# Building the relative-position bias table from one per-distance matmul, a DRAM round trip and a partition-reversing matmul

A Trainium2 kernel in raw Bass, reviewed for correctness before it was run.

## The reference

~~~python
import math
import jax, jax.numpy as jnp
from jax import lax
import numpy as np
D_MODEL = 2048
BATCH = 1
SEQ = 256
DEPTH = 2
HEAD_DIM = 128
N_HEADS = D_MODEL // HEAD_DIM
H_DIFF = N_HEADS // 4
H_FOX = (N_HEADS - H_DIFF) // 2
H_DIL = N_HEADS - H_FOX - H_DIFF
DIFF_QK_DIM = HEAD_DIM // 2
DIFF_V_DIM = HEAD_DIM
DIL_PATTERNS = ((128, 1), (512, 4), (2048, 16))
Q_BLOCK = 128
NUM_BUCKETS = 32
MAX_DISTANCE = 2048
D_FF = 4 * D_MODEL
N_MOD = 6
RMS_EPS = 1e-6
FOX_QKV = 3 * H_FOX * HEAD_DIM
DIL_QKV = 3 * H_DIL * HEAD_DIM
DIFF_QK = 4 * H_DIFF * DIFF_QK_DIM
DIFF_V = H_DIFF * DIFF_V_DIM
P_IN = FOX_QKV + H_FOX + DIL_QKV + DIFF_QK + DIFF_V
SPLIT_IDX = [FOX_QKV, FOX_QKV + H_FOX, FOX_QKV + H_FOX + DIL_QKV, FOX_QKV + H_FOX + DIL_QKV + DIFF_QK]
kernel_name = "hybrid_fox_dilated_diff_adaln"
def rmsnorm(x, g):
    x32 = x.astype(jnp.float32)
    y = x32 * lax.rsqrt(jnp.mean(x32 * x32, axis=-1, keepdims=True) + RMS_EPS)
    return (y * g.astype(jnp.float32)).astype(x.dtype)
def t5_bucket(dist):
    max_exact = NUM_BUCKETS // 2
    n = jnp.maximum(dist, 0)
    nf = jnp.maximum(n, 1).astype(jnp.float32)
    large = max_exact + (jnp.log(nf / max_exact) / math.log(MAX_DISTANCE / max_exact)
                         * (NUM_BUCKETS - max_exact)).astype(jnp.int32)
    large = jnp.minimum(large, NUM_BUCKETS - 1)
    return jnp.where(n < max_exact, n, large)
def to_heads(a, h):
    b, s, _ = a.shape
    return a.reshape(b, s, h, -1).transpose(0, 2, 1, 3)
def from_heads(a):
    b, h, s, dh = a.shape
    return a.transpose(0, 2, 1, 3).reshape(b, s, h * dh)
def fox_attention(q, k, v, log_f):
    B, H, S, dh = q.shape
    nb = S // Q_BLOCK
    scale = dh ** -0.5
    F = jnp.cumsum(log_f.astype(jnp.float32), axis=-1)
    qb = q.reshape(B, H, nb, Q_BLOCK, dh).transpose(2, 0, 1, 3, 4)
    Fb = F.reshape(B, H, nb, Q_BLOCK).transpose(2, 0, 1, 3)
    kpos = jnp.arange(S)
    def block(args):
        q_i, F_i, i = args
        qpos = i * Q_BLOCK + jnp.arange(Q_BLOCK)
        s = jnp.einsum('bhqd,bhkd->bhqk', q_i, k).astype(jnp.float32) * scale
        s = s + (F_i[..., :, None] - F[..., None, :])
        s = jnp.where(kpos[None, :] <= qpos[:, None], s, -jnp.inf)
        p = jax.nn.softmax(s, axis=-1)
        return jnp.einsum('bhqk,bhkd->bhqd', p.astype(v.dtype), v)
    o = lax.map(block, (qb, Fb, jnp.arange(nb)))
    return o.transpose(1, 2, 0, 3, 4).reshape(B, H, S, dh)
def dilated_branch(q, k, v, rel_table, window, dilation):
    B, H, S, dh = q.shape
    d = dilation
    blk = window // d
    L = S // d
    nb = -(-L // blk)
    Lp = nb * blk
    scale = dh ** -0.5
    def regroup(a):
        return a.reshape(B, H, L, d, dh).transpose(0, 1, 3, 2, 4)
    qs = jnp.pad(regroup(q), ((0, 0), (0, 0), (0, 0), (0, Lp - L), (0, 0))).reshape(B, H, d, nb, blk, dh)
    def windows(a):
        ap = jnp.pad(regroup(a), ((0, 0), (0, 0), (0, 0), (blk, Lp - L), (0, 0))).reshape(B, H, d, nb + 1, blk, dh)
        return jnp.concatenate([ap[:, :, :, :-1], ap[:, :, :, 1:]], axis=-2)
    kw, vw = windows(k), windows(v)
    qi = jnp.arange(blk)[:, None]
    ki = jnp.arange(2 * blk)[None, :]
    dist = blk + qi - ki
    key_idx = (jnp.arange(nb) * blk - blk)[:, None, None] + ki[None]
    valid = (dist >= 0) & (dist <= blk) & (key_idx >= 0)
    bias = rel_table[t5_bucket(dist * d)].transpose(2, 0, 1).astype(jnp.float32)
    s = jnp.einsum('bhrnqe,bhrnke->bhrnqk', qs, kw).astype(jnp.float32) * scale
    s = s + bias[None, :, None, None]
    s = jnp.where(valid, s, -jnp.inf)
    m = jnp.max(s, axis=-1, keepdims=True)
    e = jnp.exp(s - m)
    den = jnp.sum(e, axis=-1)
    o = jnp.einsum('bhrnqk,bhrnke->bhrnqe', (e / den[..., None]).astype(v.dtype), vw)
    lse = m[..., 0] + jnp.log(den)
    o = o.reshape(B, H, d, Lp, dh)[:, :, :, :L].transpose(0, 1, 3, 2, 4).reshape(B, H, S, dh)
    lse = lse.reshape(B, H, d, Lp)[..., :L].transpose(0, 1, 3, 2).reshape(B, H, S)
    return o, lse
def dilated_attention(q, k, v, rel_table):
    outs, lses = [], []
    for window, dilation in DIL_PATTERNS:
        o, lse = dilated_branch(q, k, v, rel_table, window, dilation)
        outs.append(o)
        lses.append(lse)
    w = jax.nn.softmax(jnp.stack(lses), axis=0)
    return jnp.einsum('pbhs,pbhsd->bhsd', w.astype(q.dtype), jnp.stack(outs))
def diff_attention(q, k, v, lam, rel_table):
    B, H, _, S, dqk = q.shape
    dv = v.shape[-1]
    nb = S // Q_BLOCK
    scale = dqk ** -0.5
    qb = q.reshape(B, H, 2, nb, Q_BLOCK, dqk).transpose(3, 0, 1, 2, 4, 5)
    kpos = jnp.arange(S)
    def block(args):
        q_i, i = args
        qpos = i * Q_BLOCK + jnp.arange(Q_BLOCK)
        dist = qpos[:, None] - kpos[None, :]
        bias = rel_table[t5_bucket(dist)].transpose(2, 0, 1).astype(jnp.float32)
        s = jnp.einsum('bhmqd,bhmkd->bhmqk', q_i, k).astype(jnp.float32) * scale
        s = s + bias[None, :, None]
        s = jnp.where(dist >= 0, s, -jnp.inf)
        p = jax.nn.softmax(s, axis=-1)
        a = p[:, :, 0] - lam * p[:, :, 1]
        return jnp.einsum('bhqk,bhkd->bhqd', a.astype(v.dtype), v)
    o = lax.map(block, (qb, jnp.arange(nb)))
    return o.transpose(1, 2, 0, 3, 4).reshape(B, H, S, dv)
def hybrid_mixer(h, w_in, b_forget, lam_q1, lam_k1, lam_q2, lam_k2, subln_g, w_out, rel_table, layer_idx):
    B, S, _ = h.shape
    proj = h @ w_in
    fox_qkv, f_logit, dil_qkv, diff_qk, diff_v = jnp.split(proj, SPLIT_IDX, axis=-1)
    qa, ka, va = [to_heads(t, H_FOX) for t in jnp.split(fox_qkv, 3, axis=-1)]
    log_f = jax.nn.log_sigmoid((f_logit + b_forget).astype(jnp.float32)).transpose(0, 2, 1)
    o_a = fox_attention(qa, ka, va, log_f)
    qb, kb, vb = [to_heads(t, H_DIL) for t in jnp.split(dil_qkv, 3, axis=-1)]
    o_b = dilated_attention(qb, kb, vb, rel_table[:, :H_DIL])
    qc, kc = [t.reshape(B, S, H_DIFF, 2, DIFF_QK_DIM).transpose(0, 2, 3, 1, 4)
              for t in jnp.split(diff_qk, 2, axis=-1)]
    vc = to_heads(diff_v, H_DIFF)
    lam_init = 0.8 - 0.6 * math.exp(-0.3 * layer_idx)
    lam = (jnp.exp(jnp.sum(lam_q1.astype(jnp.float32) * lam_k1.astype(jnp.float32)))
           - jnp.exp(jnp.sum(lam_q2.astype(jnp.float32) * lam_k2.astype(jnp.float32))) + lam_init)
    o_c = diff_attention(qc, kc, vc, lam, rel_table[:, H_DIL:])
    o_c = rmsnorm(o_c, subln_g) * (1.0 - lam_init)
    y = jnp.concatenate([from_heads(o_a), from_heads(o_b), from_heads(o_c)], axis=-1)
    return y @ w_out
def squared_relu_mlp(h, w1, w2):
    return jnp.square(jax.nn.relu(h @ w1)) @ w2
def setup_inputs(seed: int = 0) -> dict:
    key = jax.random.key(seed)
    ks = jax.random.split(key, 18)
    f32 = jnp.float32
    nrm = lambda k, shape, s: jax.random.normal(k, shape, f32) * s
    return {
        "x": nrm(ks[0], (BATCH, SEQ, D_MODEL), 1.0),
        "c": nrm(ks[1], (BATCH, D_MODEL), 1.0),
        "w_ada": nrm(ks[2], (DEPTH, D_MODEL, N_MOD * D_MODEL), 0.5 * D_MODEL ** -0.5),
        "b_ada": nrm(ks[3], (DEPTH, N_MOD * D_MODEL), 0.02),
        "norm1_g": 1.0 + nrm(ks[4], (DEPTH, D_MODEL), 0.05),
        "w_in": nrm(ks[5], (DEPTH, D_MODEL, P_IN), D_MODEL ** -0.5),
        "b_forget": 2.0 + nrm(ks[6], (DEPTH, H_FOX), 0.5),
        "lambda_q1": nrm(ks[7], (DEPTH, DIFF_QK_DIM), 0.1),
        "lambda_k1": nrm(ks[8], (DEPTH, DIFF_QK_DIM), 0.1),
        "lambda_q2": nrm(ks[9], (DEPTH, DIFF_QK_DIM), 0.1),
        "lambda_k2": nrm(ks[10], (DEPTH, DIFF_QK_DIM), 0.1),
        "diff_subln_g": 1.0 + nrm(ks[11], (DEPTH, DIFF_V_DIM), 0.05),
        "w_out": nrm(ks[12], (DEPTH, D_MODEL, D_MODEL), D_MODEL ** -0.5),
        "norm2_g": 1.0 + nrm(ks[13], (DEPTH, D_MODEL), 0.05),
        "w_mlp1": nrm(ks[14], (DEPTH, D_MODEL, D_FF), D_MODEL ** -0.5),
        "w_mlp2": nrm(ks[15], (DEPTH, D_FF, D_MODEL), D_FF ** -0.5),
        "rel_table": nrm(ks[16], (NUM_BUCKETS, H_DIL + H_DIFF), 0.5),
        "final_norm_g": 1.0 + nrm(ks[17], (D_MODEL,), 0.05),
    }
def reference(x, c, w_ada, b_ada, norm1_g, w_in, b_forget, lambda_q1, lambda_k1, lambda_q2, lambda_k2,
              diff_subln_g, w_out, norm2_g, w_mlp1, w_mlp2, rel_table, final_norm_g):
    for l in range(DEPTH):
        mod = c @ w_ada[l] + b_ada[l]
        sh1, sc1, g1, sh2, sc2, g2 = [m[:, None, :] for m in jnp.split(mod, N_MOD, axis=-1)]
        h = rmsnorm(x, norm1_g[l]) * (1.0 + sc1) + sh1
        x = x + g1 * hybrid_mixer(h, w_in[l], b_forget[l], lambda_q1[l], lambda_k1[l], lambda_q2[l],
                                  lambda_k2[l], diff_subln_g[l], w_out[l], rel_table, l)
        h = rmsnorm(x, norm2_g[l]) * (1.0 + sc2) + sh2
        x = x + g2 * squared_relu_mlp(h, w_mlp1[l], w_mlp2[l])
    return rmsnorm(x, final_norm_g)
_drawn_inputs = setup_inputs
def setup_inputs(seed=0):
    import zlib
    import numpy as np
    out = dict(_drawn_inputs(seed))
    spreads = {}
    factors = {'lambda_q1': 3.587,
     'lambda_k1': 5.643,
     'lambda_q2': 8.0,
     'lambda_k2': 7.144,
     'diff_subln_g': 4.45}
    for name, (base, spread) in spreads.items():
        noise = np.random.default_rng([zlib.crc32(name.encode()), seed]).standard_normal(out[name].shape)
        drawn = base * np.exp(spread * noise) if base else spread * noise
        out[name] = __import__('jax').numpy.asarray(drawn.astype(out[name].dtype))
    for name, factor in factors.items():
        out[name] = (out[name] * factor).astype(out[name].dtype)
    return out
~~~

## The kernel before

This version passed the check below.

Parts that the change does not touch are left out, as marked.

~~~python
from contextlib import ExitStack
import math
import numpy as np
import concourse.bass as bass
from concourse import mybir
F32 = mybir.dt.float32
F32R = mybir.dt.float32r
ALU = mybir.AluOpType
ACT = mybir.ActivationFunctionType
AX_X = mybir.AxisListType.X
P = 128
D = 2048
S = 256
DEPTH = 2
TB = S // P
KT = D // P
HD = 128
H_FOX, H_DIL, H_DIFF = 6, 6, 4
DQK = 64
D_FF = 4 * D
N_MOD = 6
EPS = 1e-6
BIG = 1e30
TOP = 3e38
NB = H_DIL + H_DIFF
NUM_BUCKETS, MAX_DISTANCE = 32, 2048
N = 512
CH = 8
RING = 4
GROUPS = 48
FF0 = 16
PART = 1024
PAIRS = 8
COL_FOX = 0
COL_F = 3 * H_FOX * HD
COL_DIL = COL_F + H_FOX
COL_DIFF = COL_DIL + 3 * H_DIL * HD
PAIR_A, PAIR_B, PAIR_T = 0, 2, 4
B_T, B_Y, B_M = 4, 6, 7
TILES_0, TILES_1 = [1] * 8, [2] * 4 + [0] * 4
TILES_B = [[1] * 6 + [0] * 2, [1] * 6 + [0] * 2, [1] * 4 + [0] * 4]
TILES_11 = [1] * 6 + [0] * 2
TILES_OUT = [1] * 10 + [0] * 6 + [1] * 8 + [2] * 4 + [0] * 4
TILES_GATE2, TILES_NEXT = [1, 0, 1, 0] + [0] * 4, [1] * 4 + [0] * 4
START_TILES = 64
OWN_TILES = 128
PARTS = (START_TILES + OWN_TILES) // 16 * DEPTH
OUT_ORDER = ([(j, k) for j in (0, 1) for k in range(6)] + [(j, k) for j in (0, 1) for k in (6, 7)]
             + [(j, k) for j in (2, 3) for k in range(CH)])
def lam_init(layer):
    return 0.8 - 0.6 * math.exp(-0.3 * layer)
def shape_constants():
    dist = np.arange(-(P - 1), 2 * P)
    n = np.maximum(dist, 0)
    half = NUM_BUCKETS // 2
    nf = np.maximum(n, 1).astype(np.float32)
    scaled = np.log(nf / np.float32(half)) / np.float32(math.log(MAX_DISTANCE / half)) * np.float32(NUM_BUCKETS - half)
    large = np.minimum(half + scaled.astype(np.int32), NUM_BUCKETS - 1)
    bucket = np.where(n < half, n, large)
    count = (dist <= 128).astype(int) + (dist % 4 == 0) + (dist % 16 == 0)
    count = np.where(dist >= 0, count, 0)
    hot = np.zeros((NUM_BUCKETS + 2, len(dist)), np.float32)
    hot[bucket, np.arange(len(dist))] = 1
    hot[NUM_BUCKETS] = np.where(count > 0, np.log(np.maximum(count, 1)), -BIG)
    hot[NUM_BUCKETS + 1] = np.where(dist >= 0, 0, -BIG)
    kinds = np.zeros((2, NB), np.float32)
    kinds[0, :H_DIL] = 1
    kinds[1, H_DIL:] = 1
    p = np.arange(P)
    causal = np.zeros((P, S), np.float32)
    causal[:, P:] = np.where(p[None, :] <= p[:, None], 0, -BIG)
    tri = (p[:, None] <= p[None, :]).astype(np.float32)
    return {"hot": hot, "kinds": kinds, "causal": causal, "tri": tri, "ident": np.eye(P, dtype=np.float32)}
def trunk(nc, x, c, w_ada, b_ada, norm1_g, w_in, b_forget, lambda_q1, lambda_k1, lambda_q2, lambda_k2,
          diff_subln_g, w_out, norm2_g, w_mlp1, w_mlp2, rel_table, final_norm_g,
          hot, kinds, causal, tri, ident, out):
    with ExitStack() as ctx:
        ctx.enter_context(nc.allow_non_contiguous_dma(reason="w_in's forget columns, broadcasts"))
        def sb(name, shape, dt=F32):
            return ctx.enter_context(nc.sbuf_tensor(name, shape, dt))
        def sem(name):
            return ctx.enter_context(nc.semaphore(name))
        x_res = sb("x_res", [P, TB, D])
        h_hi, h_lo = sb("h_hi", [P, KT, S], F32R), sb("h_lo", [P, KT, S], F32R)
        u_hi, u_lo = sb("u_hi", [P, KT, S], F32R), sb("u_lo", [P, KT, S], F32R)
        gate = sb("gate", [P, D])
        ada_raw = sb("ada_raw", [P, 4, PART])
        ada_acc = sb("ada_acc", [P, 2, PART])
        w_raw = sb("w_raw", [P, RING, 2, N])
        w_hi, w_lo = sb("w_hi", [P, RING, 2, N], F32R), sb("w_lo", [P, RING, 2, N], F32R)
        area = sb("area", [P, 7168])
        bias = sb("bias", [P, NB, S])
        ident_sb, tri_sb = sb("ident_sb", [P, P]), sb("tri_sb", [P, P])
        causal_sb = sb("causal_sb", [P, S])
# ... lines 95 to 108 left out
        ps = ctx.enter_context(nc.psum_tensor("ps", [P, 8, 512], F32))
        qkv = area[:, 0:3072].rearrange("p (g t n) -> p g t n", g=3, t=TB)
        q_t, k_t = area[:, 3072:3584], area[:, 3584:4096]
        z = area[:, 4096:5632].rearrange("p (m n) -> p m n", n=384)
        f_row = area[:, 5376:5632]
        f_one = area[:, 4864:5376].rearrange("p (a n) -> p a n", a=2)
        pair_bias = f_one
        p_t = area[:, 5632:6400].rearrange("p (a n) -> p a n", a=2)
        y32 = area[:, 6400:6912]
        mlp_acc = area[:, 0:4096].rearrange("p (t n) -> p t n", t=TB)
        u_tok = area[:, 4096:5120].rearrange("p (t n) -> p t n", t=TB)
        u32 = area[:, 5120:6144].rearrange("p (b n) -> p b n", b=2)
        gated = area[:, 0:1024].rearrange("p (t n) -> p t n", t=TB)
        squares = area[:, 1024:2560], area[:, 2560:3072]
        xn = area[:, 4096:6144].rearrange("p (b t n) -> p b t n", b=2, t=TB)
        h32 = area[:, 6144:7168].rearrange("p (b n) -> p b n", b=2)
        final_g = ada_acc[:, :, :].rearrange("p s n -> p (s n)")
        hot_sb = area[0:34, 0:383]
        rows_sb = area[0:80, 512:640]
        table_sb = area[0:34, 640:650]
        lam_sb = area[:, 1024:1536].rearrange("p (a l d) -> p a l d", a=4, l=DEPTH)
        lam_junk = area[:, 1536:1792].rearrange("p (a d) -> p a d", a=4)
        w_landed = [sem(f"w_landed{s}") for s in range(RING)]
        w_rounded = sem("w_rounded")
        w_split = sem("w_split")
        w_used = sem("w_used")
        a_landed = [sem(f"a_landed{s}") for s in range(4)]
        a_done = sem("a_done")
        acc_zeroed = sem("acc_zeroed")
        acc_bias = [sem(f"acc_bias{s}") for s in range(2)]
        mod_summed = sem("mod_summed")
        mod_out = sem("mod_out")
        out_act = sem("out_act")
        out_dve = sem("out_dve")
        gated_done = sem("gated_done")
        x_first = sem("x_first")
        sq_done = sem("sq_done")
# ... lines 146 to 148 left out
        xt_done = sem("xt_done")
        h32_done, h_rounded, h_split = sem("h32_done"), sem("h_rounded"), sem("h_split")
        wf_landed, wf_rounded, wf_split = sem("wf_landed"), sem("wf_rounded"), sem("wf_split")
        f_logits, f_x, f_a, f_e, f_l, f_min, f_log = (sem(k) for k in (
            "f_logits", "f_x", "f_a", "f_e", "f_l", "f_min", "f_log"))
        f_sums, f_copied, f_masked = sem("f_sums"), sem("f_copied"), sem("f_masked")
        qk_turned, qk_copied = sem("qk_turned"), sem("qk_copied")
        scored, z_done, exp_done, rden_done, rlam_done, first_scaled, p_done = (sem(k) for k in (
            "scored", "z_done", "exp_done", "rden_done", "rlam_done", "first_scaled", "p_done"))
        p_turned, p_copied, y_done, y_hi, y_lo = (sem(k) for k in ("p_turned", "p_copied", "y_done", "y_hi", "y_lo"))
        ysq_done, yms_done, yrs_done, yn_done, yn_turned, y32_done = (sem(k) for k in (
            "ysq_done", "yms_done", "yrs_done", "yn_done", "yn_turned", "y32_done"))
        relu_done, relu_turned, u32_done, u_rounded, u_split = (sem(k) for k in (
            "relu_done", "relu_turned", "u32_done", "u_rounded", "u_split"))
        acc_clear, acc_gated, acc_added = sem("acc_clear"), sem("acc_gated"), sem("acc_added")
        s_const, s_rows, s_x, s_lam, s_small, s_fin = (sem(k) for k in (
            "s_const", "s_rows", "s_x", "s_lam", "s_small", "s_fin"))
        fill_done, rows_turned, cols_done = sem("fill_done"), sem("rows_turned"), sem("cols_done")
        bias_mm, bias_out, lam_dot, lam_exp, lam_diff, lam_done = (sem(k) for k in (
            "bias_mm", "bias_out", "lam_dot", "lam_exp", "lam_diff", "lam_done"))
        bias_taken, stood, stood_pool = sem("bias_taken"), sem("stood"), sem("stood_pool")
        y_final, s_out = sem("y_final"), sem("s_out")
        def tiles0(l):
            return START_TILES + l * (OWN_TILES + START_TILES)
        def chunk_no(l, g):
            return CH * (GROUPS * l + g)
        W_IN_GROUPS, DVE_GROUPS, GATED_GROUPS = 12, 20, 12
        def dve_before(l, f):
            return DVE_GROUPS * l + 4 + 4 * f
        block = ctx.enter_context(nc.Block())
        @block.sync
        def _(sp):
            def load_chunk(q, s, sources):
                sp.wait_ge(w_split, q + 1)
                for lo, width, src in sources:
                    sp.dma_start(w_raw[:, s, :, lo:lo + width], src).then_inc(w_landed[s], 32 // len(sources))
            def load_tile(layer, t, k, col):
                sp.wait_ge(a_done, t + 1)
                sp.dma_start(ada_raw[:, k % 4, :], w_ada[layer, k * P:(k + 1) * P, bass.ds(col, PART)])\
                  .then_inc(a_landed[k % 4], 16)
            def group(q, sources, before, tiles):
                for c in range(CH):
                    load_chunk(q + c, c % RING, sources(c))
                    counts, first, tile = before if c < 4 else tiles
                    at = c + 4 if c < 4 else c - 4
                    for n in range(first + sum(counts[:at]), first + sum(counts[:at + 1])):
                        tile(n)
            none = ([0] * 8, 0, None)
            sp.dma_start(rows_sb[0:16, :], c.rearrange("b (k p) -> (b k) p", p=P)).then_inc(s_rows, 16)
            sp.dma_start(rows_sb[16:48, :], norm1_g.rearrange("l (k p) -> (l k) p", p=P)).then_inc(s_rows, 16)
            sp.dma_start(rows_sb[48:80, :], norm2_g.rearrange("l (k p) -> (l k) p", p=P)).then_inc(s_rows, 16)
            sp.dma_start(ident_sb[:], ident).then_inc(s_rows, 16)
            for t in range(4):
                load_tile(0, t, t, 0)
            sp.dma_start(tri_sb[:], tri).then_inc(s_const, 16)
            sp.dma_start(causal_sb[:], causal).then_inc(s_const, 16)
            sp.dma_start(hot_sb, hot).then_inc(s_const, 16)
            sp.dma_start(table_sb[0:NUM_BUCKETS, :], rel_table).then_inc(s_const, 16)
            sp.dma_start(table_sb[NUM_BUCKETS:NUM_BUCKETS + 2, :], kinds).then_inc(s_const, 16)
            for n, v in enumerate((lambda_q1, lambda_k1, lambda_q2, lambda_k2)):
                for l in range(DEPTH):
                    sp.dma_start(lam_sb[:, n, l, :], v[l:l + 1, :].to_broadcast([P, DQK])).then_inc(s_lam, 16)
            for l in range(DEPTH):
                sp.dma_start(sub_raw[:, l:l + 1], diff_subln_g[l].rearrange("(p a) -> p a", a=1)).then_inc(s_small, 16)
                for t in range(TB):
                    sp.dma_start(bf[:, l, t, :], b_forget[l:l + 1, :].to_broadcast([P, H_FOX])).then_inc(s_small, 16)
            for t in range(TB):
                sp.dma_start(x_res[:, t, :], x[0, t * P:(t + 1) * P, :]).then_inc(s_x, 16)
            for t in range(4, START_TILES):
                load_tile(0, t, t % 16, t // 16 * PART)
            for l in range(DEPTH):
                wi = w_in[l].rearrange("(k p) n -> p k n", p=P)
                wo = w_out[l].rearrange("(k p) n -> p k n", p=P)
                w1 = w_mlp1[l].rearrange("(k p) n -> p k n", p=P)
                w2 = w_mlp2[l].rearrange("(k p) n -> p k n", p=P)
                def two(first, second):
                    return lambda c: [(a * S, S, wi[:, 2 * c:2 * c + 2, bass.ds(col, S)])
                                      for a, col in enumerate((first, second))]
                def fox_qk(i):
                    return two(COL_FOX + S * i, COL_FOX + H_FOX * HD + S * i)
                def fox_v_dil_q(i):
                    return two(COL_FOX + 2 * H_FOX * HD + S * i, COL_DIL + S * i)
                def dil_kv(i):
                    return two(COL_DIL + H_DIL * HD + S * i, COL_DIL + 2 * H_DIL * HD + S * i)
                t0 = tiles0(l)
                tile_a = lambda n: load_tile(l, t0 + n, n, 2 * D)
                group(chunk_no(l, 0), fox_qk(0), none, (TILES_0, 0, tile_a))
                group(chunk_no(l, 1), fox_v_dil_q(0), (TILES_0, 0, tile_a), (TILES_1, 8, tile_a))
                def triple(i, qk, qv):
# ... lines 238 to 241 left out
                    group(q + 2 * CH, qv, (TILES_B[1], 6, tile), (TILES_B[2], 12, tile))
                with sp.Fori(0, 2) as i:
                    triple(i, fox_qk(i + 1), fox_v_dil_q(i + 1))
                triple(2, two(COL_DIFF, COL_DIFF + 512), two(COL_DIFF + S, COL_DIFF + 1024))
# ... lines 246 to 253 left out
                for first in (0, 2):
                    counts = TILES_NEXT if first else TILES_GATE2
                    counts = [0] * 8 if first and l == DEPTH - 1 else counts
                    with sp.Fori(0, 2) as i:
                        def tile_e(n):
                            if first:
# ... lines 260 to 262 left out
                        for j in range(8):
                            if j < 4:
                                src = lambda c: [(0, N, w1[:, 2 * c:2 * c + 2, bass.ds(D * i + (D * first + N * j), N)])]
                            else:
                                src = lambda c: [(0, N, w2[:, bass.ds(KT * i + (KT * first + 2 * c), 2), N * (j - 4):N * (j - 3)])]
                            group(chunk_no(l, FF0) + 8 * CH * (first + i) + CH * j, src, none, (counts, sum(counts) * j, tile_e))
            sp.wait_ge(mod_summed, PARTS)
            sp.dma_start(final_g, final_norm_g.rearrange("(a n) -> a n", a=1).to_broadcast([P, D])).then_inc(s_fin, 16)
            for n in range(4 * TB):
                t, j = n % TB, n // TB
                sp.wait_ge(y_final, n + 1)
                sp.dma_start(out[0, t * P:(t + 1) * P, N * j:N * j + N], x_res[:, t, N * j:N * j + N]).then_inc(s_out, 16)
            sp.wait_ge(s_out, 16 * 4 * TB)
        @block.gpsimd
        def _(pool):
# ... lines 278 to 286 left out
            def start_part(n, slot, free, layer, col):
# ... lines 288 to 291 left out
                pool.wait_ge(acc_zeroed, n + 1)
                pool.dma_start(ada_acc[0:1, slot, :], b_ada[layer:layer + 1, bass.ds(col, PART)]).then_inc(acc_bias[slot], 16)
            def inv_rms(n):
                pool.wait_ge(stat_ms, n + 1)
# ... lines 296 to 323 left out
        def _(act):
            def round_chunk(q, s, turn):
                act.wait_ge(w_landed[s], 32 * turn)
                act.wait_ge(w_used, q + 1)
                act.activation(w_hi[:, s], w_raw[:, s], ACT.Copy).then_inc(w_rounded, 1)
            def group(l, g, side, take_out, last=False):
                turn = 2 * GROUPS * l + 2 * g
# ... lines 331 to 338 left out
            def mod_column(n, dst):
                act.wait_ge(mod_summed, n + 1)
                act.activation(dst, ps[:, B_M, 0:8], ACT.Copy).then_inc(mod_out, 1)
            def mod_row(n, col):
                act.wait_ge(mod_summed, n + 1)
                act.activation(gate[:, bass.ds(col, N)], ps[:, B_Y, :], ACT.Copy)
                act.activation(gate[:, bass.ds(col + N, N)], ps[:, B_M, :], ACT.Copy).then_inc(mod_out, 1)
            def qkv_out(l, g, slot, bank):
                act.wait_ge(w_used, RING + CH * GROUPS * l + CH * g + CH)
                act.activation(qkv[:, slot, 0, :], ps[:, bank, :], ACT.Copy)
                act.activation(qkv[:, slot, 1, :], ps[:, bank + 1, :], ACT.Copy).then_inc(out_act, 1)
            def qk_copy(pair, scale):
                act.wait_ge(qk_turned, pair + 1)
                act.activation(q_t, ps[:, B_T, :], ACT.Copy, scale=scale)
                act.activation(k_t, ps[:, B_T + 1, :], ACT.Copy).then_inc(qk_copied, 1)
            def exps(pair, maps):
                act.wait_ge(z_done, pair + 1)
# ... lines 356 to 361 left out
            def p_copy(pair):
                act.wait_ge(p_turned, pair + 1)
                act.activation(p_t[:, 0, :], ps[:, B_T, 0:384], ACT.Copy)
                act.activation(p_t[:, 1, :], ps[:, B_T + 1, 0:384], ACT.Copy).then_inc(p_copied, 1)
            def y_round(pair, k):
                act.wait_ge(y_done, pair + 1)
                act.activation(u_hi[:, bass.ds(k, 2), :], ps[:, B_Y, :].rearrange("p (a n) -> p a n", a=2), ACT.Copy)\
                   .then_inc(y_hi, 1)
            def y_squares(pair):
# ... lines 371 to 375 left out
            def y_gain(l, n, k):
                act.wait_ge(yn_turned, n + 1)
                act.activation(y32, ps[:, B_M, :], ACT.Copy, scale=sub_col[:, l:l + 1]).then_inc(y32_done, 1)
                act.wait_ge(y32_done, n + 1)
                act.activation(u_hi[:, k:k + 2, :], y32.rearrange("p (a n) -> p a n", a=2), ACT.Copy).then_inc(y_hi, 1)
            def squares_ahead(n, groups):
                act.wait_ge(out_dve, groups)
# ... lines 383 to 394 left out
            def build_h(n):
                act.wait_ge(gsc_done, n + 1)
                for u in range(8):
                    act.wait_ge(xt_done, 8 * n + u + 1)
                    if u >= 2:
                        act.wait_ge(h_split, 8 * n + u - 1)
                    for a in range(2):
                        k = 2 * u + a
                        last = act.activation(h32[:, u % 2, a * S:(a + 1) * S], ps[:, B_T + u % 2, a * S:(a + 1) * S],
                                              ACT.Identity, scale=gsc[:, k:k + 1], bias=mods[:, n % 2, 0, k:k + 1])
                    last.then_inc(h32_done, 1)
                    act.wait_ge(h32_done, 8 * n + u + 1)
                    act.activation(h_hi[:, 2 * u:2 * u + 2, :], h32[:, u % 2, :].rearrange("p (a n) -> p a n", a=2),
                                   ACT.Copy).then_inc(h_rounded, 1)
            act.wait_ge(rows_turned, 1)
            act.activation(cols[:], ps[:, B_T, 0:80], ACT.Copy).then_inc(cols_done, 1)
            act.wait_ge(lam_dot, 1)
            act.activation(lam_e[:], lam_s[:], ACT.Exp).then_inc(lam_exp, 1)
            for b in range(6):
                n = min(50, S - 50 * b)
                act.wait_ge(bias_mm, b + 1)
                act.activation(bias[:, :, 50 * b:50 * b + n],
                               ps[:, b % 4, 0:n * NB].rearrange("p (j h) -> p h j", h=NB), ACT.Copy).then_inc(bias_out, 1)
            act.wait_ge(s_x, 32)
            act.wait_ge(fill_done, 1)
            for t in range(TB):
                act.activation(area[:, D * (t + 1):D * (t + 2)], x_res[:, t, :], ACT.Square, accum_out=ssq[:, t, 0:1])\
                   .then_inc(sq_done, 2)
            for n in range(4):
                mod_column(n, mods[:, 0, n // 2, 8 * (n % 2):8 * (n % 2) + 8])
            for n in range(RING):
                round_chunk(n, n, 1)
            for l in range(DEPTH):
                n0, pair0, last_layer = tiles0(l) // 16, PAIRS * l, l == DEPTH - 1
                if l:
                    squares_ahead(2 * l, DVE_GROUPS * l - 1)
                    squares_rest(2 * l, GATED_GROUPS * l, DVE_GROUPS * l)
                build_h(2 * l)
                def round_forget():
                    act.wait_ge(wf_landed, 16 * (l + 1))
                    act.activation(wf_hi[:], wf_raw[:], ACT.Copy).then_inc(wf_rounded, 1)
                def log_forget():
                    act.wait_ge(f_x, l + 1)
# ... lines 438 to 440 left out
                    act.wait_ge(f_e, l + 1)
                    act.activation(fl[:], fe[:], ACT.Ln, bias=1.0).then_inc(f_l, 1)
                group(l, 0, {0: round_forget, 7: log_forget}, lambda: qkv_out(l, 0, 0, PAIR_B))
                def forget_copy():
                    act.wait_ge(f_sums, l + 1)
                    act.activation(f_row[0:H_FOX, :], ps[0:H_FOX, B_M, 0:S], ACT.Copy).then_inc(f_copied, 1)
                group(l, 1, {3: forget_copy, 5: lambda: mod_row(n0, 0)}, lambda: qkv_out(l, 1, 1, PAIR_T))
                with act.Fori(0, 3) as i:
                    def mixer(pair, k):
                        return {0: lambda: qk_copy(pair, HD ** -0.5), 1: lambda: exps(pair, 2),
                                3: lambda: p_copy(pair), 4: lambda: y_round(pair, k)}
                    group(l, 3 * i + 2, mixer(2 * i + pair0, 2 * i), lambda: qkv_out(l, 3 * i + 2, 2, PAIR_B))
                    group(l, 3 * i + 3, mixer(2 * i + (pair0 + 1), 2 * i + H_FOX), lambda: qkv_out(l, 3 * i + 3, 0, PAIR_A))
                    mods2 = mods[:, 1].rearrange("p a k -> p (a k)")
                    group(l, 3 * i + 4, {5: lambda: mod_column(i + (n0 + 1), mods2[:, bass.ds(8 * i, 8)])},
                          lambda: qkv_out(l, 3 * i + 4, 1, PAIR_T))
                pair = pair0 + 6
# ... lines 458 to 471 left out
                def quarter(first, i):
                    f = i + (4 * l + first)
                    for j in range(8):
                        def squared():
                            for b in range(2):
# ... lines 477 to 482 left out
                                act.activation(u_hi[:, k:k + 2, :], u32[:, b, :].rearrange("p (a n) -> p a n", a=2),
                                               ACT.Copy).then_inc(u_rounded, 1)
                        def relu():
                            act.wait_ge(w_used, 8 * CH * i + (RING + chunk_no(l, FF0) + 8 * CH * first + CH * (j + 1)))
# ... lines 487 to 509 left out
        def _(dve):
# ... lines 511 to 572 left out
            def y_split(pair, k):
                dve.wait_ge(y_hi, pair + 1)
                dve.tensor_tensor(u_lo[:, bass.ds(k, 2), :], ps[:, B_Y, :].rearrange("p (a n) -> p a n", a=2),
                                  u_hi[:, bass.ds(k, 2), :].bitcast(F32), ALU.subtract).then_inc(y_lo, 1)
            def y_norm(n):
                dve.wait_ge(ysq_done, n + 1)
# ... lines 579 to 632 left out
            for a in range(2):
                for l in range(DEPTH):
                    last = dve.tensor_tensor_reduce(lam_junk[:, 2 * a + l], lam_sb[:, 2 * a, l], lam_sb[:, 2 * a + 1, l],
                                                    1.0, 0.0, ALU.mult, ALU.add, lam_s[:, 2 * a + l:2 * a + l + 1])
            last.then_inc(lam_dot, 1)
            dve.wait_ge(lam_exp, 1)
            dve.tensor_tensor(lam_d[:], lam_e[:, 2:4], lam_e[:, 0:2], ALU.subtract).then_inc(lam_diff, 1)
            dve.wait_ge(lam_diff, 1)
            dve.wait_ge(s_small, 16 * 3 * DEPTH)
            for l in range(DEPTH):
                dve.tensor_scalar(neglam[:, l:l + 1], lam_d[:, l:l + 1], -lam_init(l), None, ALU.add)
                dve.tensor_scalar(sub_col[:, l:l + 1], sub_raw[:, l:l + 1], 1.0 - lam_init(l), None, ALU.mult)\
                   .then_inc(lam_done, 1)
            dve.wait_ge(cols_done, 1)
            for t in range(START_TILES):
# ... lines 648 to 651 left out
            for l in range(DEPTH):
# ... lines 653 to 659 left out
                def forget_logits():
# ... lines 661 to 663 left out
                    dve.wait_ge(f_x, l + 1)
                    dve.tensor_scalar(fm[:], fx[:], 0.0, None, ALU.min).then_inc(f_min, 1)
                def forget_logs():
                    dve.wait_ge(f_min, l + 1)
# ... lines 668 to 672 left out
                with dve.Fori(0, 3) as i:
# ... lines 674 to 681 left out
                    def take_bias():
                        dve.tensor_copy(pair_bias, bias[:, bass.ds(2 * i, 2), :]).then_inc(bias_taken, 1)
                        dve.wait_ge(bias_taken, i + (3 * l + 1))
                    pf, pd = 2 * i + pair0, 2 * i + (pair0 + 1)
# ... lines 686 to 781 left out
        def _(pe):
            def multiply(q, s, k, hi, lo, bank, first, last):
                pe.wait_ge(w_split, RING + q + 1)
                for a in range(2):
                    for t in range(TB):
# ... lines 787 to 790 left out
                        mm = pe.matmul(o, x_hi, w_lo[:, s, a, :], start=False, stop=last and a == 1)
                mm.then_inc(w_used, 1)
            def group(q, hi, lo, bank, side={}, ahead={}):
                for c in range(CH):
# ... lines 795 to 799 left out
            def sum_columns(n, slot):
# ... lines 801 to 803 left out
                for m in range(8):
                    mm = pe.matmul(ps[:, B_M, m:m + 1], ada_acc[:, slot, m * P:(m + 1) * P], ones[:, 0:1], start=True, stop=True)
                mm.then_inc(mod_summed, 1)
            def sum_rows(n, slot):
                pe.wait_ge(a_done, 16 * n + 20)
                pe.wait_ge(mod_out, n)
                pe.matmul(ps[:, B_Y, :], ones[:, 0:P], ada_acc[:, slot, 0:N], start=True, stop=True)
                pe.matmul(ps[:, B_M, :], ones[:, 0:P], ada_acc[:, slot, N:2 * N], start=True, stop=True).then_inc(mod_summed, 1)
            def turn_piece(n, s):
                pe.wait_ge(xn_done, 4 * n + s + 1)
                if s:
                    pe.wait_ge(h32_done, 8 * n + 2 * s)
                for u in range(2):
                    for a in range(2):
                        for t in range(TB):
                            col = (2 * u + a) * P
                            mm = pe.transpose(ps[:, B_T + u, a * S + t * P:a * S + (t + 1) * P],
                                              xn[:, s % 2, t, col:col + P], ident_sb[:])
                    mm.then_inc(xt_done, 1)
            def norm_group(n, q, bank, side={}):
                def need(c):
# ... lines 825 to 830 left out
            def turn_qk(pair, outs, q, k):
                pe.wait_ge(out_act, outs)
                for b, (slot, col) in enumerate((q, k)):
                    for a in range(2):
                        for t in range(TB):
                            mm = pe.transpose(ps[:, B_T + b, a * S + t * P:a * S + (t + 1) * P],
                                              qkv[:, slot, t, col + a * HD:col + (a + 1) * HD], ident_sb[:])
                mm.then_inc(qk_turned, 1)
            def score(pair, kind, parts, fox_pairs=None):
                pe.wait_ge(qk_copied, pair + 1)
# ... lines 841 to 844 left out
                for a in range(2):
                    for b in range(TB):
                        keys = P * (b + 1)
                        o = ps[:, B_Y + a, P * b:P * b + keys]
                        mm = pe.matmul(o, q_t[:, a * S + b * P:a * S + (b + 1) * P], k_t[:, a * S:a * S + keys],
                                       start=True, stop=kind != "fox")
                        if kind == "fox":
                            pe.matmul(o, f_one[0:H_FOX, a, b * P:(b + 1) * P], ones[0:H_FOX, 0:keys], start=False, stop=False)
                            mm = pe.matmul(o, minus[:, :], f_one[0:H_FOX, a, 0:keys], start=False, stop=True)
                mm.then_inc(scored, 1)
            def score_diff(pair, parts):
                pe.wait_ge(qk_copied, pair + 1)
                pe.wait_ge(y_lo, pair + 1)
                pe.wait_ge(mod_out, parts)
                for a in range(2):
                    for m in range(2):
                        r = slice(DQK * m, DQK * (m + 1))
                        for b in range(TB):
                            keys = P * (b + 1)
                            mm = pe.matmul(ps[:, B_T + 2 * a + m, P * b:P * b + keys],
                                           q_t[r, a * S + b * P:a * S + (b + 1) * P], k_t[r, a * S:a * S + keys],
                                           start=True, stop=True)
                mm.then_inc(scored, 1)
            def turn_p(pair):
                pe.wait_ge(p_done, pair + 1)
                for a in range(2):
                    for n in range(3):
                        mm = pe.transpose(ps[:, B_T + a, n * P:(n + 1) * P], z[:, a, n * P:(n + 1) * P], ident_sb[:])
                mm.then_inc(p_turned, 1)
            def mix(pair, slot, col):
                pe.wait_ge(p_copied, pair + 1)
                for a in range(2):
                    v = [qkv[:, slot, t, col + a * HD:col + (a + 1) * HD] for t in range(TB)]
                    pe.matmul(ps[:, B_Y, a * S:(a + 1) * S], v[0], p_t[:, a, 0:S], start=True, stop=False)
                    mm = pe.matmul(ps[:, B_Y, a * S + P:(a + 1) * S], v[1], p_t[:, a, S:384], start=False, stop=True)
                mm.then_inc(y_done, 1)
            def mix_diff(pair, slot, col):
                pe.wait_ge(p_copied, pair + 1)
                for a in range(2):
                    v = [qkv[:, slot, t, col + a * HD:col + (a + 1) * HD] for t in range(TB)]
                    o = [ps[:, B_Y, (2 * a + t) * P:(2 * a + t + 1) * P] for t in range(TB)]
                    pe.matmul(o[0], p_t[:, a, 0:P], v[0], start=True, stop=True)
                    pe.matmul(o[1], p_t[:, a, P:2 * P], v[0], start=True, stop=False)
                    mm = pe.matmul(o[1], p_t[:, a, 2 * P:3 * P], v[1], start=False, stop=True)
                mm.then_inc(y_done, 1)
            def turn_y(n):
                pe.wait_ge(yn_done, n + 1)
                for m in range(4):
                    mm = pe.transpose(ps[:, B_M, m * P:(m + 1) * P], y32[:, m * P:(m + 1) * P], ident_sb[:])
                mm.then_inc(yn_turned, 1)
            pe.wait_ge(s_rows, 64)
            pe.transpose(ps[:, B_T, 0:80], rows_sb, ident_sb[0:80, 0:80]).then_inc(rows_turned, 1)
            pe.wait_ge(s_const, 80)
            for b in range(6):
                if b >= 4:
                    pe.wait_ge(bias_out, b - 3)
                for j in range(50 * b, min(50 * b + 50, S)):
                    mm = pe.matmul(ps[:, b % 4, (j - 50 * b) * NB:(j - 50 * b + 1) * NB], hot_sb[:, 2 * P - 1 - j:3 * P - 1 - j],
                                   table_sb, start=True, stop=True)
                mm.then_inc(bias_mm, 1)
            pe.wait_ge(fill_done, 1)
            for n in range(4):
                sum_columns(n, n % 2)
            for l in range(DEPTH):
                n0, pair0 = tiles0(l) // 16, PAIRS * l
                outs = W_IN_GROUPS * l
                norm_group(2 * l, chunk_no(l, 0), PAIR_B)
                pe.wait_ge(wf_split, l + 1)
                pe.wait_ge(mod_out, n0)
                for t in range(TB):
                    for k in range(KT):
                        x_hi, x_lo = (v[:, k, t * P:(t + 1) * P] for v in (h_hi, h_lo))
                        o = ps[:, B_M, t * H_FOX:(t + 1) * H_FOX]
                        pe.matmul(o, x_hi, wf_hi[:, k, :], start=k == 0, stop=False)
                        pe.matmul(o, x_lo, wf_hi[:, k, :], start=False, stop=False)
                        mm = pe.matmul(o, x_hi, wf_lo[:, k, :], start=False, stop=k == KT - 1)
                mm.then_inc(f_logits, 1)
                def cumulate():
                    pe.wait_ge(f_log, l + 1)
                    o = ps[0:H_FOX, B_M, :]
                    pe.matmul(o[:, 0:P], lf[:, 0, :], tri_sb[:], start=True, stop=True)
                    pe.matmul(o[:, P:S], lf[:, 0, :], ones[:, 0:P], start=True, stop=False)
                    pe.matmul(o[:, P:S], lf[:, 1, :], tri_sb[:], start=False, stop=True).then_inc(f_sums, 1)
                def gate_first():
                    pe.wait_ge(f_copied, l + 1)
# ... lines 930 to 973 left out
                for first in (0, 2):
                    with pe.Fori(0, 2) as i:
                        f = i + (4 * l + first)
                        before = 4 * i + (DVE_GROUPS * l + 4 + 4 * first)
                        for j in range(8):
                            def turn_hidden():
# ... lines 980 to 983 left out
                                for b in range(2):
                                    for a in range(2):
                                        for t in range(TB):
                                            col = (2 * b + a) * P
                                            mm = pe.transpose(ps[:, B_T + b, a * S + t * P:a * S + (t + 1) * P],
                                                              u_tok[:, t, col:col + P], ident_sb[:])
                                    mm.then_inc(relu_turned, 1)
                            ahead, side = {}, {}
                            if j in (0, 1):
# ... lines 993 to 1006 left out
_INS = ["x", "c", "w_ada", "b_ada", "norm1_g", "w_in", "b_forget", "lambda_q1", "lambda_k1", "lambda_q2", "lambda_k2",
        "diff_subln_g", "w_out", "norm2_g", "w_mlp1", "w_mlp2", "rel_table", "final_norm_g"]
def kernel(**inputs):
# ... lines 1010 to 1014 left out
    handles = {name: nc.dram_tensor(f"in_{name}", a.shape, mybir.dt.from_np(a.dtype), kind="ExternalInput").ap()
               for name, a in arrays.items()}
    out = nc.dram_tensor("out_0", (1, S, D), F32, kind="ExternalOutput").ap()
# ... lines 1018 to 1021 left out
~~~

## The change

The start-up code built the bias table for ten heads with 256 small matmuls, one per key column. The new version computes the bias once per distance in a single matmul, stores that 10 by 383 table in a DRAM scratch tensor, and reads it back with an overlapping access pattern so that each partition gets a window shifted by one. The constants are stored in reversed distance order, so the windows arrive with partitions mirrored. Five matmuls against an anti-identity matrix put them in order, two heads per PSUM bank, and the Scalar engine copies them into `bias`.

~~~diff
--- before.py
+++ after.py
@@ -58,8 +58,9 @@
     large = np.minimum(half + scaled.astype(np.int32), NUM_BUCKETS - 1)
     bucket = np.where(n < half, n, large)
     count = (dist <= 128).astype(int) + (dist % 4 == 0) + (dist % 16 == 0)
     count = np.where(dist >= 0, count, 0)
+    dist, count, bucket = dist[::-1], count[::-1], bucket[::-1]
     hot = np.zeros((NUM_BUCKETS + 2, len(dist)), np.float32)
     hot[bucket, np.arange(len(dist))] = 1
     hot[NUM_BUCKETS] = np.where(count > 0, np.log(np.maximum(count, 1)), -BIG)
     hot[NUM_BUCKETS + 1] = np.where(dist >= 0, 0, -BIG)
@@ -69,12 +70,13 @@
     p = np.arange(P)
     causal = np.zeros((P, S), np.float32)
     causal[:, P:] = np.where(p[None, :] <= p[:, None], 0, -BIG)
     tri = (p[:, None] <= p[None, :]).astype(np.float32)
-    return {"hot": hot, "kinds": kinds, "causal": causal, "tri": tri, "ident": np.eye(P, dtype=np.float32)}
+    return {"hot": hot, "kinds": kinds, "causal": causal, "tri": tri, "ident": np.eye(P, dtype=np.float32),
+            "flip": np.eye(P, dtype=np.float32)[::-1]}
 def trunk(nc, x, c, w_ada, b_ada, norm1_g, w_in, b_forget, lambda_q1, lambda_k1, lambda_q2, lambda_k2,
           diff_subln_g, w_out, norm2_g, w_mlp1, w_mlp2, rel_table, final_norm_g,
-          hot, kinds, causal, tri, ident, out):
+          hot, kinds, causal, tri, ident, flip, out):
     with ExitStack() as ctx:
         ctx.enter_context(nc.allow_non_contiguous_dma(reason="w_in's forget columns, broadcasts"))
         def sb(name, shape, dt=F32):
             return ctx.enter_context(nc.sbuf_tensor(name, shape, dt))
@@ -123,8 +125,11 @@
         xn = area[:, 4096:6144].rearrange("p (b t n) -> p b t n", b=2, t=TB)
         h32 = area[:, 6144:7168].rearrange("p (b n) -> p b n", b=2)
         final_g = ada_acc[:, :, :].rearrange("p s n -> p (s n)")
         hot_sb = area[0:34, 0:383]
+        by_dist = area[0:NB, 1792:2175]
+        flip_sb = area[:, 640 + 16:640 + 16 + P]
+        flipped = area[:, 4096 + 512:4096 + 512 + NB * S].rearrange("p (h j) -> p h j", h=NB)
         rows_sb = area[0:80, 512:640]
         table_sb = area[0:34, 640:650]
         lam_sb = area[:, 1024:1536].rearrange("p (a l d) -> p a l d", a=4, l=DEPTH)
         lam_junk = area[:, 1536:1792].rearrange("p (a d) -> p a d", a=4)
@@ -163,12 +168,14 @@
         acc_clear, acc_gated, acc_added = sem("acc_clear"), sem("acc_gated"), sem("acc_added")
         s_const, s_rows, s_x, s_lam, s_small, s_fin = (sem(k) for k in (
             "s_const", "s_rows", "s_x", "s_lam", "s_small", "s_fin"))
         fill_done, rows_turned, cols_done = sem("fill_done"), sem("rows_turned"), sem("cols_done")
-        bias_mm, bias_out, lam_dot, lam_exp, lam_diff, lam_done = (sem(k) for k in (
-            "bias_mm", "bias_out", "lam_dot", "lam_exp", "lam_diff", "lam_done"))
+        bias_mm, dist_mm, dist_out, dist_saved, flipped_in, bias_out, lam_dot, lam_exp, lam_diff, lam_done = (sem(k) for k in (
+            "bias_mm", "dist_mm", "dist_out", "dist_saved", "flipped_in", "bias_out", "lam_dot", "lam_exp", "lam_diff", "lam_done"))
         bias_taken, stood, stood_pool = sem("bias_taken"), sem("stood"), sem("stood_pool")
         y_final, s_out = sem("y_final"), sem("s_out")
+        scratch = nc.dram_tensor("bias_by_distance", (NB, 383), F32).ap()
+        blocks = bass.AP(tensor=scratch.tensor, offset=scratch.offset, ap=[[1, P], [383, NB], [1, S]])
         def tiles0(l):
             return START_TILES + l * (OWN_TILES + START_TILES)
         def chunk_no(l, g):
             return CH * (GROUPS * l + g)
@@ -202,8 +209,9 @@
                 load_tile(0, t, t, 0)
             sp.dma_start(tri_sb[:], tri).then_inc(s_const, 16)
             sp.dma_start(causal_sb[:], causal).then_inc(s_const, 16)
             sp.dma_start(hot_sb, hot).then_inc(s_const, 16)
+            sp.dma_start(flip_sb, flip).then_inc(s_const, 16)
             sp.dma_start(table_sb[0:NUM_BUCKETS, :], rel_table).then_inc(s_const, 16)
             sp.dma_start(table_sb[NUM_BUCKETS:NUM_BUCKETS + 2, :], kinds).then_inc(s_const, 16)
             for n, v in enumerate((lambda_q1, lambda_k1, lambda_q2, lambda_k2)):
                 for l in range(DEPTH):
@@ -215,8 +223,14 @@
             for t in range(TB):
                 sp.dma_start(x_res[:, t, :], x[0, t * P:(t + 1) * P, :]).then_inc(s_x, 16)
             for t in range(4, START_TILES):
                 load_tile(0, t, t % 16, t // 16 * PART)
+                if t == 8:
+                    sp.wait_ge(dist_out, 1)
+                    sp.dma_start(scratch, by_dist).then_inc(dist_saved, 16)
+                if t == 16:
+                    sp.wait_ge(dist_saved, 16)
+                    sp.dma_start(flipped, blocks).then_inc(flipped_in, 16)
             for l in range(DEPTH):
                 wi = w_in[l].rearrange("(k p) n -> p k n", p=P)
                 wo = w_out[l].rearrange("(k p) n -> p k n", p=P)
                 w1 = w_mlp1[l].rearrange("(k p) n -> p k n", p=P)
@@ -409,13 +423,14 @@
             act.wait_ge(rows_turned, 1)
             act.activation(cols[:], ps[:, B_T, 0:80], ACT.Copy).then_inc(cols_done, 1)
             act.wait_ge(lam_dot, 1)
             act.activation(lam_e[:], lam_s[:], ACT.Exp).then_inc(lam_exp, 1)
-            for b in range(6):
-                n = min(50, S - 50 * b)
-                act.wait_ge(bias_mm, b + 1)
-                act.activation(bias[:, :, 50 * b:50 * b + n],
-                               ps[:, b % 4, 0:n * NB].rearrange("p (j h) -> p h j", h=NB), ACT.Copy).then_inc(bias_out, 1)
+            act.wait_ge(dist_mm, 1)
+            act.activation(by_dist, ps[0:NB, 0, 0:383], ACT.Copy).then_inc(dist_out, 1)
+            for h in range(0, NB, 2):
+                act.wait_ge(bias_mm, h // 2 + 1)
+                act.activation(bias[:, h:h + 2, :], ps[:, h // 2 % 4, :].rearrange("p (a n) -> p a n", a=2), ACT.Copy)\
+                   .then_inc(bias_out, 1)
             act.wait_ge(s_x, 32)
             act.wait_ge(fill_done, 1)
             for t in range(TB):
                 act.activation(area[:, D * (t + 1):D * (t + 2)], x_res[:, t, :], ACT.Square, accum_out=ssq[:, t, 0:1])\
@@ -893,16 +908,15 @@
                     mm = pe.transpose(ps[:, B_M, m * P:(m + 1) * P], y32[:, m * P:(m + 1) * P], ident_sb[:])
                 mm.then_inc(yn_turned, 1)
             pe.wait_ge(s_rows, 64)
             pe.transpose(ps[:, B_T, 0:80], rows_sb, ident_sb[0:80, 0:80]).then_inc(rows_turned, 1)
-            pe.wait_ge(s_const, 80)
-            for b in range(6):
-                if b >= 4:
-                    pe.wait_ge(bias_out, b - 3)
-                for j in range(50 * b, min(50 * b + 50, S)):
-                    mm = pe.matmul(ps[:, b % 4, (j - 50 * b) * NB:(j - 50 * b + 1) * NB], hot_sb[:, 2 * P - 1 - j:3 * P - 1 - j],
-                                   table_sb, start=True, stop=True)
-                mm.then_inc(bias_mm, 1)
+            pe.wait_ge(s_const, 96)
+            pe.matmul(ps[0:NB, 0, 0:383], table_sb, hot_sb, start=True, stop=True).then_inc(dist_mm, 1)
+            pe.wait_ge(flipped_in, 16)
+            for h in range(0, NB, 2):
+                if h // 2 >= 4:
+                    pe.wait_ge(bias_out, h // 2 - 3)
+                pe.matmul(ps[:, h // 2 % 4, :], flip_sb, flipped[:, h:h + 2, :], start=True, stop=True).then_inc(bias_mm, 1)
             pe.wait_ge(fill_done, 1)
             for n in range(4):
                 sum_columns(n, n % 2)
             for l in range(DEPTH):
~~~

## The check

The check is the build for the chip, then a run in the instruction-level simulator with its race detector on. The run must end, and the outputs must be finite and agree with the reference within bounds. The ways it can end:

A. it passes
B. a data race: two accesses to the same memory (SBUF, PSUM or DRAM) that nothing orders, a PSUM bank conflict among them
C. a semaphore race: a wait that different increments can meet, or an increment or clear that is not ordered with a wait and can change what the wait sees
D. deadlock or hang: instructions wait on each other for ever, whether the build finds the cycle, the simulator stops, or the run times out
E. NaN or inf turns up in an output or on the way
F. wrong values: finite, but they differ from the reference by more than the check allows
G. a read of memory that was never written or still holds another tile's data, or an access out of bounds
H. the build refuses the kernel: no space, an operand or instruction that the hardware rules do not allow, or a check of the builder such as low-precision accumulation
I. the chip stops the program with an error

## The review, before the run

**Index algebra.** The old code used `hot_sb[:, 2 * P - 1 - j:3 * P - 1 - j]`, so `bias[p, h, j]` is original entry 255 + p − j.
- The table is now reversed: entry i holds original entry 382 − i.
- `blocks` gives `flipped[q, h, j]` = reversed entry q + j, which is original entry 382 − q − j.
- The flip has a one where k + m = 127, so q = 127 − p and the result is 255 + p − j. This matches.
- `dist`, `count` and `bucket` are all reversed before `hot` is filled, so the mask rows follow.

**Bounds.** The largest scratch index is 127 + 9·383 + 255 = 3829, and the tensor holds 3830 elements. `by_dist` is written whole before it is stored, and `flipped` is written whole before it is read.

**Area columns.** The live ranges are disjoint:
- `hot_sb` 0–383, `rows_sb` 512–640, `table_sb` 640–650, `flip_sb` 656–784
- `lam_sb` 1024–1536, `lam_junk` 1536–1792, `by_dist` 1792–2175, `flipped` 4608–7168

**Reuse of `by_dist` and `flipped`.** The start-up Square writes columns 2048–6144, over part of both. ACT reaches it only after `act.wait_ge(bias_mm, h // 2 + 1)` has run up to 5.
- The PE issues those matmuls after `flipped_in`, and that load was issued after `dist_saved`. The store's read of `by_dist` and the PE's reads of `flipped` are therefore finished.
- `xn` and `h32` come later still, behind `sq_done`.
- `qkv_out` over `flip_sb` and `hot_sb` is behind the same ACT waits.

**DRAM.** `sp.wait_ge(dist_saved, 16)` stands between the scratch write and the read. The Trainium skill's DMA page says queue order alone does not order two DMAs, so this wait is needed, and it is there. Overlap in a source is allowed.

**PSUM.** The distance matmul uses bank 0, 383 columns. The first flip matmul reuses bank 0 after the chain `dist_out`, `dist_saved`, `flipped_in`, so ACT has read it. At h = 8 bank 0 comes round again, behind `bias_out` ≥ 1. Each output is 512 fp32, one full bank. The transposed rows sit in bank 4.

**Counts.** `s_const` receives six DMAs, 96, and the visible waiter asks for 96. `bias_mm` and `bias_out` now reach 5 instead of 6. No visible wait asks for 6, but a wait in the omitted lines would hang.

**Deadlock.** SP now blocks at t = 8 and t = 16 inside the tile loop.
- `dist_out` needs the rows and the constants (already issued), the transpose of the rows and its copy, the `lam` exchange between DVE and ACT, and one matmul. None of these needs a later tile.
- PE starts `sum_columns` only after `flipped_in`. Issuing tile 16 needs `a_done` ≥ 17; with four initial credits, which the waits at t = 0–3 imply, that is tiles 0–12.
- Those tiles lie in part 0, with its own `ada_acc` slot, and need no PE sum. No cycle closes.

**Numerics.** Everything is fp32. The −1e30 entries meet only 0 and 1, and zero times a finite number adds nothing. The largest magnitude stays far below overflow.

**Least trusted.** `pe.matmul(ps[:, h // 2 % 4, :], flip_sb, flipped[:, h:h + 2, :], ...)` pairs a [128, 512] output with a [128, 2, 256] moving operand. The element counts and order agree, but a builder that compares shapes exactly would refuse it. ACT's copies rearrange explicitly; this call does not. The skill's FP8 material uses a three-dimensional moving operand, which argues against an exact-shape check. `dram_tensor` without `kind` and the negative-stride `flip` array are smaller doubts of the same sort.

Chances: A 0.82, B 0.03, C 0.01, D 0.03, E 0.01, F 0.02, G 0.01, H 0.06, I 0.01.

Forecast: A

## The result

The version passed the check.

## Which parts matter

Each of these was run through the same check:

- the change without its part at lines 219 to 219 (from `for l in range(DEPTH):`) of the kernel before: deadlocked ("DeadlockException: Deadlock detected! / simulate(): machine quiescent with 30 timeline(s) still parked — deadlock: /   core 0 I-11652: parked on DeviceAcquire { device: Engine { engine: PE, component: WAIT_STAGE }, role: OTHER, parts: DeviceParts { mask: 65535, mode: 0 } }")
- the change without its part at lines 413 to 904 (from `for b in range(6):`) of the kernel before: failed with a semaphore race ("SemaphoreRace: PE (I-11654) waits for semaphore $172 s_const >= 80, which can be met by SP (I-64) (incremented it to 16), SP (I-65) (incremented it to 32), SP (I-66) (incremented it to 48), SP (I-67) (incremented it to 64), SP (I-68) (incremented it to 80) and also by SP (I-65) (incremented it to 32), SP (I-66) (incremented it to 48), SP (I-67) (incremented it to 64), SP (I-68) (incremented it to 80), SP (I-69) (incremented it to 96): on hardware the wait may pass after either.")

## Why

**Values.** The old slice `hot_sb[:, 2 * P - 1 - j:3 * P - 1 - j]` made `bias[p, h, j]` original entry 255 + p − j.
- The reversal line makes entry i of the new table original entry 382 − i. `ap=[[1, P], [383, NB], [1, S]]` then makes `flipped[q, h, j]` entry 382 − q − j.
- The matrix `np.eye(P, dtype=np.float32)[::-1]` has its ones where row and column add to 127. Output partition p therefore receives q = 127 − p, which gives 255 + p − j again.
- An unreversed table, or `ident` in place of `flip`, would put wrong finite biases into the scores (not run). The reversal has to cover `count` and `dist` as well as `bucket`, because one mask row uses `count` and the other uses `dist`.
- Each flipped sum has one term times 1 and 127 terms times 0. It stays finite because the masks use `BIG = 1e30`. A mask of minus infinity would give NaN at 0 times infinity (not run).

**The DRAM trip.** ACT writes `by_dist` and raises `dist_out`. SP waits for it, stores the table, waits on `sp.wait_ge(dist_saved, 16)`, and only then issues the load that raises `flipped_in`.
- In PE's code, `pe.wait_ge(flipped_in, 16)` stands after the distance matmul and before every flip matmul. Its only printed producer is SP's load inside the tile loop.
- With those SP lines left out, the run deadlocked with a PE instruction parked. This fits a wait that nothing raises, though the message does not name the semaphore.

**The constant count.** The load of `flip_sb` adds a sixth increment to `s_const`, so the wait rose from 80 to 96.
- With the ACT and PE parts left out, the old wait for 80 came back beside six loads. The detector refused it, because SP increments I-64 to I-68 or I-65 to I-69 could each satisfy it.
- At 96 all six must land, so only one set can meet the wait.

**Reuse of `area`.** `by_dist` takes columns 1792–2175 and `flipped` takes 4608–7168. ACT's start-up Square overwrites 2048–6144.
- ACT reaches the Square only after the five `bias_mm` waits.
- Those matmuls stand behind `flipped_in`, and that load stands behind `dist_saved`. Both the store's read and the matmuls' reads are finished by then.
- Moving the Square above the bias copies would remove that order (not run).

**PSUM.** Bank 0 holds the ten distance rows first. Its first flip output comes after ACT's copy, through `dist_out`, `dist_saved` and `flipped_in`. At h = 8 bank 0 returns behind `bias_out` ≥ 1.
- Layer 0's first projection group uses banks 2 and 3. Its matmuls wait on `w_split`, whose chunks ACT rounds only after its bias copies. The DVE half of that chain is left out above.

**SP blocking in the tile loop.** The wait for `dist_out` sits at t = 8 and the readback at t = 16.
- PE's column sums stand after the `flipped_in` wait. DVE can go on filling its two accumulator slots until a slot must be freed by such a sum.
- Tile 16 waits for `a_done` ≥ 17. The wait for `16 * n + 20` in `sum_rows` points to four initial credits (the wait in `sum_columns` is left out above), so that is 13 consumed tiles, all in part 0.
- A readback placed after the third part has to begin could close a cycle of SP, DVE, GpSimd and PE. This was not run and rests partly on left-out lines.

**Not settled.** No run left out `dist_saved`, `dist_out` or the `bias_out` wait alone. The pass does show that no left-out wait still needs `bias_mm` or `bias_out` to reach six.

## On a chip

The simulator pass gives no chip run, so the precision of the chip's fp32 matmul, through which every bias value now passes twice, stays open; nothing shown settles it. The ordering of the DRAM store before the readback rests on the code's wait for the full 16 and on the Trainium skill's DMA page, which says that the full increment means the data has landed.

## The review in hindsight

The forecast of A was right. Two steps decided it: the index algebra, which ended at 255 + p − j as in the old slice, and the chain from `dist_out` through `dist_saved` and `flipped_in` to `bias_mm`, which covered both the DRAM trip and the reuse of `area`. The count "six DMAs, 96" is the one that the run without the ACT and PE parts, with its wait for 80, bears on directly.

The place it trusted least, the [128, 512] output against a [128, 2, 256] moving operand, was accepted by the builder.

One gap is real but harmless. The PSUM paragraph follows the reuse of bank 0 ("At h = 8 bank 0 comes round again") and does not say what keeps the first projection group off banks 2 and 3 until ACT has copied the biases. `round_chunk` standing after the bias copies in ACT's code, together with `pe.wait_ge(w_split, RING + q + 1)`, would have closed it but for the DVE half, which is left out.

## What to carry to other kernels

When a change adds a load to a shared semaphore, recheck every wait on it; a wait that has to cover all the loads must ask for the full new total: here a wait for 80 with six increments of 16 was refused as a semaphore race. When a table goes through DRAM, wait for the store's full increment before issuing the load, since the skill's DMA page says that sharing a queue does not order them. Check that every new wait has a producer that is issued; leaving out the two SP transfers here ended in a deadlock.
